# A change to a kernel

A Trainium2 kernel in raw Bass. Each change is traced through the code before it is run; then its result is given, and at the end why.

## The inputs

From the reference program:

~~~python
D_MODEL = 1024
BATCH = 1
SEQ = 512
DEPTH = 2
ATT_HEADS = 8
ATT_KV_HEADS = 2
HEAD_DIM = 64
WINDOW = 128
ROT_DIM = HEAD_DIM // 4
ROPE_THETA = 500000.0
SGU_GROUPS = 8
SGU_GROUP_DIM = 64
CHUNK = 128
CONV_WIDTH = 3
CONV_DIM = D_MODEL
D_FF = 2816
PLE_DIM = 256
N_EVEN = (DEPTH + 1) // 2
N_ODD = DEPTH // 2
ALPHA = (2 * DEPTH) ** 0.25
BETA = (8 * DEPTH) ** -0.25
LN_EPS = 1e-5
Q_W = ATT_HEADS * HEAD_DIM
KV_W = ATT_KV_HEADS * HEAD_DIM
SGU_W = SGU_GROUPS * SGU_GROUP_DIM
AB_IN = Q_W + 2 * KV_W + 2 * SGU_W
AB_OUT = Q_W + SGU_W
kernel_name = "hybrid_gmlp_swa_shortconv_deepnorm"
_drawn_inputs = setup_inputs
def setup_inputs(seed: int = 0) -> dict:
    key = jax.random.key(seed)
    ks = jax.random.split(key, 24)
    nrm = jax.random.normal
    f32 = jnp.float32
    x = nrm(ks[0], (BATCH, SEQ, D_MODEL), f32)
    p = nrm(ks[1], (DEPTH, BATCH, SEQ, PLE_DIM), f32)
    offset = jax.random.randint(ks[2], (BATCH, 1), 0, 4096, dtype=jnp.int32)
    positions = offset + jnp.arange(SEQ, dtype=jnp.int32)[None, :]
    ln_g = 1.0 + 0.02 * nrm(ks[3], (DEPTH, 3, D_MODEL), f32)
    ln_b = 0.02 * nrm(ks[4], (DEPTH, 3, D_MODEL), f32)
    ffn_w_gate = nrm(ks[5], (DEPTH, 2, D_MODEL, D_FF), f32) * D_MODEL ** -0.5
    ffn_w_up = nrm(ks[6], (DEPTH, 2, D_MODEL, D_FF), f32) * D_MODEL ** -0.5
    ffn_w_down = nrm(ks[7], (DEPTH, 2, D_FF, D_MODEL), f32) * (D_FF ** -0.5 * BETA)
    ab_w_in = nrm(ks[8], (N_EVEN, D_MODEL, AB_IN), f32) * D_MODEL ** -0.5
    ab_sinks = nrm(ks[9], (N_EVEN, ATT_HEADS), f32)
    sgu_ln_g = 1.0 + 0.02 * nrm(ks[10], (N_EVEN, SGU_W), f32)
    sgu_ln_b = 0.02 * nrm(ks[11], (N_EVEN, SGU_W), f32)
    sgu_w_s = nrm(ks[12], (N_EVEN, SGU_GROUPS, CHUNK, CHUNK), f32) * CHUNK ** -0.5
    sgu_b_s = 1.0 + 0.1 * nrm(ks[13], (N_EVEN, SGU_GROUPS, CHUNK), f32)
    ab_w_out = nrm(ks[14], (N_EVEN, AB_OUT, D_MODEL), f32) * (AB_OUT ** -0.5 * BETA)
    sc_w_in = nrm(ks[15], (N_ODD, D_MODEL, 3 * CONV_DIM), f32) * D_MODEL ** -0.5
    sc_conv_w = nrm(ks[16], (N_ODD, CONV_WIDTH, CONV_DIM), f32) * CONV_WIDTH ** -0.5
    sc_w_out = nrm(ks[17], (N_ODD, CONV_DIM, D_MODEL), f32) * (CONV_DIM ** -0.5 * BETA)
    ple_w_proj = nrm(ks[18], (DEPTH, PLE_DIM, D_MODEL), f32) * PLE_DIM ** -0.5
    ple_w_gate = nrm(ks[19], (DEPTH, D_MODEL, D_MODEL), f32) * D_MODEL ** -0.5
    return {"x": x, "p": p, "positions": positions, "ln_g": ln_g, "ln_b": ln_b,
            "ffn_w_gate": ffn_w_gate, "ffn_w_up": ffn_w_up, "ffn_w_down": ffn_w_down,
            "ab_w_in": ab_w_in, "ab_sinks": ab_sinks, "sgu_ln_g": sgu_ln_g, "sgu_ln_b": sgu_ln_b,
            "sgu_w_s": sgu_w_s, "sgu_b_s": sgu_b_s, "ab_w_out": ab_w_out,
            "sc_w_in": sc_w_in, "sc_conv_w": sc_conv_w, "sc_w_out": sc_w_out,
            "ple_w_proj": ple_w_proj, "ple_w_gate": ple_w_gate}
def setup_inputs(seed=0):
    import zlib
    import numpy as np
    out = dict(_drawn_inputs(seed))
    spreads = {}
    factors = {'ab_sinks': 8.0, 'sgu_ln_g': 8.0, 'sgu_ln_b': 8.0, 'sgu_b_s': 3.789}
    for name, (base, spread) in spreads.items():
        noise = np.random.default_rng([zlib.crc32(name.encode()), seed]).standard_normal(out[name].shape)
        drawn = base * np.exp(spread * noise) if base else spread * noise
        out[name] = __import__('jax').numpy.asarray(drawn.astype(out[name].dtype))
    for name, factor in factors.items():
        out[name] = (out[name] * factor).astype(out[name].dtype)
    return out
~~~

## The kernel

This version passes the check below. Parts that the changes do not touch are left out, as marked.

~~~python
from contextlib import ExitStack
import concourse.bass as bass
import numpy as np
from concourse import mybir
F32 = mybir.dt.float32
F32R = mybir.dt.float32r
I32 = mybir.dt.int32
ALU = mybir.AluOpType
ACT = mybir.ActivationFunctionType
AX = mybir.AxisListType
P = 128
T = 512
TH = T // 2
D = 1024
DT = D // P
# ... lines 16 to 20 left out
RING = 4
SLAB = 8 * P
HEADS, KV_HEADS, HEAD_DIM = 8, 2, 64
QT = HEADS * HEAD_DIM // P
BLOCKS = T // P
# ... lines 26 to 37 left out
def plan_slabs():
    first, aux_only, n = {}, set(), 0
    for layer in range(DEPTH):
# ... lines 41 to 57 left out
def split_two_pi():
    c1 = float(np.floor(TWO_PI * 2.0 ** 9) / 2.0 ** 9)
    rest = TWO_PI - c1
    scale = 2.0 ** (11 - np.floor(np.log2(rest)))
    c2 = float(np.floor(rest * scale) / scale)
    return c1, c2, float(TWO_PI - c1 - c2)
def build_program(nc, xT, pT, positions, ln_gb, w_up, w_down8, w_down6, w_mix0, w_mix1, w_ple,
                  sinks, sgu_gb, sgu_wT, sgu_b, conv_w, consts, outT):
    FIRST, AUX_ONLY, N_SLABS = plan_slabs()
    def uses(n):
        return sum(1 for m in range(n % RING, n, RING) if m not in AUX_ONLY)
    ctx = ExitStack()
    with ctx:
        def sb(name, shape, dt=F32):
            return ctx.enter_context(nc.sbuf_tensor(name, shape, dt))
        def sem(name):
            return ctx.enter_context(nc.semaphore(name))
# ... lines 75 to 77 left out
        xf = sb("xf", [P, DT * T])
# ... lines 79 to 83 left out
        sum_z, sum_q = sb("sum_z", [P, T]), sb("sum_q", [P, T])
        square = sb("square", [P, 2, T])
# ... lines 86 to 98 left out
        stats6 = sb("stats6", [P, BLOCKS, 6])
        stats2 = sb("stats2", [P, BLOCKS, 2])
# ... lines 101 to 103 left out
        scratch = sb("scratch", [P, 14080])
# ... lines 105 to 113 left out
        v_act = carve(BLOCKS * T)
# ... lines 115 to 125 left out
        bank = [ctx.enter_context(nc.psum_tensor(f"bank{b}", [P, T], F32)) for b in range(8)]
        loaded = [sem(f"loaded{s}") for s in range(RING)]
        const_loaded = sem("const_loaded")
        x_loaded = [sem(f"x_loaded{c}") for c in range(len(X_CHUNKS))]
        head_loaded = [[sem(f"head_loaded{c}_{s}") for s in range(HEAD)] for c in range(2)]
        head_hi, head_lo = sem("head_hi"), sem("head_lo")
        p_loaded = sem("p_loaded")
        hi_ready, lo_ready, slab_done = sem("hi_ready"), sem("lo_ready"), sem("slab_done")
        bank_read = [sem(f"bank_read{b}") for b in range(RING)]
        h_hi_ready, h_lo_ready = sem("h_hi_ready"), sem("h_lo_ready")
        x_hi_ready, x_lo_ready = sem("x_hi_ready"), sem("x_lo_ready")
        p_hi_ready, p_lo_ready = sem("p_hi_ready"), sem("p_lo_ready")
        const_ready = sem("const_ready")
        pool_chain, dve_chain, act_chain = sem("pool_chain"), sem("dve_chain"), sem("act_chain")
# ... lines 140 to 147 stand in the diff
        spread_ready, normed_ready, xf_ready = sem("spread_ready"), sem("normed_ready"), sem("xf_ready")
        ple_done, ple_read, mixed_in = sem("ple_done"), sem("ple_read"), sem("mixed_in")
        angle_ready, table_ready = sem("angle_ready"), sem("table_ready")
        rot_done, rot_ready = sem("rot_done"), sem("rot_ready")
        v_turned, vz_ready = sem("v_turned"), sem("vz_ready")
        scores_done, scores_read, max_ready, exp_ready = (
            sem("scores_done"), sem("scores_read"), sem("max_ready"), sem("exp_ready"))
        probs_ready, turned, probsT_ready, pv_done = (
            sem("probs_ready"), sem("turned"), sem("probsT_ready"), sem("pv_done"))
        gelu_v, v_var, v_std, v_scaled, v_normed = (
            sem("gelu_v"), sem("v_var"), sem("v_std"), sem("v_scaled"), sem("v_normed"))
        gelu_u, spatial_done, spatial_read, sgu_ready = (
            sem("gelu_u"), sem("spatial_done"), sem("spatial_read"), sem("sgu_ready"))
        conv_m = sem("conv_m")
        out_stored = sem("out_stored")
        def tile(buf, k):
            return buf[:, bass.ds(k * T, T)] if not isinstance(k, int) else buf[:, k * T:(k + 1) * T]
        H_BEFORE, count = {}, 0
        for layer in range(DEPTH):
# ... lines 167 to 175 left out
        WHOLE, FIRST_HALF, SECOND_HALF = None, 0, 1
        CHAIN = [5 * (norm // 3) + 2 * (norm % 3) for norm in range(3 * DEPTH)]
        def halved(layer, which):
            return 2 * layer + which
        def part_of(part, width=T):
# ... lines 181 to 192 left out
        def _(sp):
# ... lines 194 to 199 left out
            def load_x(c):
                d0, d1 = X_CHUNKS[c]
                sp.dma_start(xf[:, d0 * T:d1 * T], xT[:, d0:d1, :].rearrange("p d t -> p (d t)")).then_inc(x_loaded[c], 16)
# ... lines 203 to 303 left out
        def _(act):
# ... lines 305 to 311 left out
            for c, (k0, k1) in enumerate(PIECES):
                for j in range(HEAD):
                    act.wait_ge(head_loaded[c][j] if c < 2 else loaded[j], 16)
                    nc.scalar.activation(w_hi[:, j, k0 * P:k1 * P], raw[:, j, k0 * P:k1 * P],
                                         ACT.Copy).then_inc(head_hi if c < 2 else hi_ready, 1)
                split_chunk(c + 1)
            act.wait_ge(loaded[HEAD], 16)
            nc.scalar.activation(w_hi[:, HEAD, :], raw[:, HEAD, :], ACT.Copy).then_inc(hi_ready, 1)
# ... lines 320 to 327 left out
            def warm(func):
                nc.scalar.activation(warm_tile[:, 1:2], mean_col[:, 0:1], func)
            def refill(n, i=0):
                m = n + RING
                if m < N_SLABS:
                    act.wait_ge(loaded[m % RING], 16 * (m // RING + 1) + 16 * i)
                    nc.scalar.activation(w_hi[:, m % RING, :], raw[:, m % RING, :], ACT.Copy).then_inc(hi_ready, 1)
            act.wait_ge(const_ready, 5)
            warm(ACT.Silu)
            def up_pair(n, jj, hc, h_tile, i=0):
                b = n % RING
                act.wait_ge(slab_done, n + 1 + RING * i)
                nc.scalar.activation(gate[:, jj, :], bank[b][:, :], ACT.Silu).then_inc(bank_read[b], 1)
                refill(n, i)
                act.wait_ge(slab_done, n + 2 + RING * i)
                refill(n + 1, i)
                act.wait_ge(bank_read[(n + 1) % RING], uses(n + 1) + 1 + i)
                nc.scalar.activation(h_tile, inner[:, jj, :], ACT.Copy).then_inc(h_hi_ready, 1)
            def ffn(layer, half, o_hi):
                for g, ft in enumerate(FT_GROUPS):
# ... lines 348 to 351 left out
                    if g < 2:
                        n = FIRST["down", layer, half, g]
                        with act.Fori(0, DT // RING) as i:
                            for j in range(RING):
                                act.wait_ge(slab_done, n + j + 1 + RING * i)
# ... lines 357 to 362 left out
                    if half == 1 and g == 0:
                        act.wait_ge(p_loaded, 16 * (layer + 1))
                        nc.scalar.activation(p_hi[:, :], p_raw, ACT.Copy).then_inc(p_hi_ready, 1)
            def final_products(norm, n0, part):
                warm(ACT.Sqrt)
                for d in range(DT):
# ... lines 369 to 372 left out
                    act.wait_ge(bank_read[n % RING], uses(n) + 1)
                    nc.scalar.activation(square[:, d % 2, cols], tile(xf, d)[:, cols],
                                         ACT.Square).then_inc(square_ready, 1)
                    if d < DT - 1:
                        refill(n)
            def deviation(norm, part, scale):
                c = CHAIN[norm] + (part or 0)
                cols = part_of(part, BLOCKS)
                act.wait_ge(var_ready, c + 1)
                nc.scalar.activation(small[:, 8:12][:, cols], small[:, 4:8][:, cols], ACT.Sqrt,
                                     bias=eps[:, scale:scale + 1]).then_inc(std_ready, 1)
            def gain_and_bias(norm, d, hi, part, signals):
                c, g0 = norm * DT + d, 3 * DEPTH * DT
                for dst, signal in ((tile_part(hi, d, part), signals[0]), (tile_part(xf, d, part), signals[1])):
                    nc.scalar.activation(dst, temp[:, d % 2, part_of(part)], ACT.Identity, scale=gb[:, c:c + 1],
                                         bias=gb[:, g0 + c:g0 + c + 1]).then_inc(signal, 1)
# ... lines 389 to 394 stand in the diff
                    act.wait_ge(normed_ready, norm * DT + d + 1)
                    gain_and_bias(norm, d, hi, WHOLE, (x_hi_ready, xf_ready))
                    extra(d)
            def normalise_halves(layer, which, scale, hi, next_func, n7):
                norm, hn = 3 * layer + which, halved(layer, which)
                deviation(norm, FIRST_HALF, scale)
                act.wait_ge(slab_done, n7 + 1)
                refill(n7)
                act.wait_ge(second_read, hn + 1)
                nc.scalar.activation(square[:, 1, TH:T], tile(xf, DT - 1)[:, TH:T],
                                     ACT.Square).then_inc(second_square, 1)
                for d in range(DT):
                    act.wait_ge(first_normed, hn * DT + d + 1)
# ... lines 408 to 414 left out
            def attention_mixer(o_hi):
                m0, h0 = FIRST["mix", 0], H_BEFORE["mix", 0]
                def take(n, dst, func=ACT.Copy):
                    act.wait_ge(slab_done, n + 1)
                    nc.scalar.activation(dst, bank[n % RING][:, :], func).then_inc(bank_read[n % RING], 1)
                def exps(u):
# ... lines 421 to 428 left out
                    nc.scalar.activation(sm[:, par, 8:10], sm[:, par, 4:6], ACT.Exp).then_inc(act_chain, 1)
                    act.wait_ge(act_chain, 3 * u + 3)
                    nc.scalar.activation(warm_tile[:, 2:3], mean_col[:, 0:1], ACT.Copy).then_inc(exp_ready, 1)
                def turned_out(u):
# ... lines 433 to 438 left out
                    nc.scalar.activation(dst, src, ACT.Copy).then_inc(probsT_ready, 1)
                def att_out(n):
                    act.wait_ge(pv_done, QT * (n + 1))
                    dst = o_hi[:, 0:QT * T].rearrange("p (j t) -> p j t", j=QT)[:, :, n * P:(n + 1) * P]
                    src = bank[7][:, :].rearrange("p (j t) -> p j t", j=QT)
                    nc.scalar.activation(dst, src, ACT.Copy).then_inc(h_hi_ready, 1)
                for j in range(QT):
                    take(m0 + j, tile(q, j))
                    refill(m0 + j)
                take(m0 + 4, square[:, 0, :])
                refill(m0 + 4)
                for w in range(STEPS):
                    n = m0 + 5 + w
# ... lines 452 to 462 stand in the diff
                        act.wait_ge(slab_done, n + 1)
                        refill(n)
                    if w == 0:
                        act.wait_ge(v_turned, 1)
                        act.wait_ge(const_ready, 7)
                        vz4 = vz.rearrange("p (g n c) -> p g n c", g=2, n=BLOCKS)
                        src = bank[6][:, :].rearrange("p (n c) -> p n c", n=BLOCKS)
                        for g in range(2):
                            c = slice(g * HEAD_DIM, (g + 1) * HEAD_DIM)
                            nc.scalar.activation(vz4[:, g, :, c], src[:, :, c], ACT.Copy).then_inc(vz_ready, 1)
                    for u in (2 * w, 2 * w + 1):
                        if 2 <= u < UNITS + 2:
# ... lines 475 to 481 stand in the diff
                    if w >= 3 and w % 2 == 1:
                        att_out((w - 3) // 2)
                    if w == UNITS // 2:
                        for j in range(4):
                            act.wait_ge(bank_read[(m0 + 10 + j) % RING], uses(m0 + 10 + j) + 1)
                            nc.scalar.activation(tile(u_act, j), tile(u_act, j),
                                                 ACT.Gelu_apprx_tanh).then_inc(gelu_u, 1)
                for j in range(4):
                    act.wait_ge(sgu_ready, j + 1)
                    nc.scalar.activation(tile(o_hi, QT + j), inner[:, j % 2, :], ACT.Copy).then_inc(h_hi_ready, 1)
            def conv_mixer(o_hi):
                m0 = FIRST["mix", 1]
                def gate_and_z(n, i=0):
                    for jj in range(2):
                        g = n + 2 * jj
                        act.wait_ge(slab_done, g + 1 + RING * i)
                        act.wait_ge(bank_read[(g + 1) % RING], uses(g + 1) + i)
                        nc.scalar.activation(gate[:, jj, :], bank[g % RING][:, :],
                                             ACT.Copy).then_inc(bank_read[g % RING], 1)
                        refill(g, i)
                        act.wait_ge(slab_done, g + 2 + RING * i)
# ... lines 503 to 506 left out
                with act.Fori(0, DT // RING) as i:
                    for j in range(RING):
                        act.wait_ge(slab_done, n + j + 1 + RING * i)
                        refill(n + j, i)
                        act.wait_ge(bank_read[(n + j) % RING], uses(n + j) + 1 + i)
                        nc.scalar.activation(tile(o_hi, RING * i + j), inner[:, j % 2, :],
                                             ACT.Copy).then_inc(h_hi_ready, 1)
            def ple_step(layer):
                pp0 = FIRST["ple_proj", layer]
                def take(p):
                    if p % 4 == 3:
                        act.wait_ge(slab_done, pp0 + p // 4 + 1)
                    else:
                        act.wait_ge(ple_done, 6 * layer + 3 * (p // 4) + p % 4 + 1)
# ... lines 521 to 534 stand in the diff
                return after_last, extra
            def ple_gates(layer, o_hi):
                n0 = FIRST["ple_gate", layer]
                for d in range(DT):
                    n = n0 + d
                    act.wait_ge(slab_done, n + 1)
                    if d >= 2:
                        act.wait_ge(mixed_in, DT * layer + d - 1)
                    nc.scalar.activation(gate[:, d % 2, :], bank[n % RING][:, :],
                                         ACT.Sigmoid).then_inc(bank_read[n % RING], 1)
# ... lines 545 to 547 left out
                    if layer == 0:
                        act.wait_ge(mixed_in, DT * layer + d + 1)
                        nc.scalar.activation(tile(o_hi, d), tile(xf, d), ACT.Copy).then_inc(x_hi_ready, 1)
            for layer in range(DEPTH):
# ... lines 552 to 562 left out
                after_last, extra = ple_step(layer)
# ... lines 564 to 569 left out
        def _(dve):
            chain = [0]
            def link(ins):
                chain[0] += 1
                ins.then_inc(dve_chain, 1)
                dve.wait_ge(dve_chain, chain[0])
            def refill(n, i=0):
                m = n + RING
                if m < N_SLABS:
                    dve.wait_ge(hi_ready, m + 1 + RING * i)
                    nc.vector.tensor_tensor(w_lo[:, m % RING, :], raw[:, m % RING, :],
                                            w_hi[:, m % RING, :].bitcast(F32), ALU.subtract).then_inc(lo_ready, 1)
# ... lines 582 to 591 left out
            def up_pair(n, jj, hc, o_hi, o_lo, k, i=0):
                refill(n, i)
                dve.wait_ge(bank_read[n % RING], uses(n) + 1 + i)
                dve.wait_ge(slab_done, n + 2 + RING * i)
                b = (n + 1) % RING
                nc.vector.tensor_tensor(inner[:, jj, :], gate[:, jj, :], bank[b][:, :],
                                        ALU.mult).then_inc(bank_read[b], 1)
# ... lines 599 to 602 left out
            def add_into(z, product, first, scale):
                if first:
                    return nc.vector.scalar_tensor_tensor(out=z, in0=z, scalar=scale, in1=product,
                                                          op0=ALU.mult, op1=ALU.add)
                return nc.vector.tensor_tensor(z, z, product, ALU.add)
            def add_product(n, z, first, scale, i=0):
                b = n % RING
                dve.wait_ge(slab_done, n + 1 + RING * i)
                add_into(z, bank[b][:, :], first, scale).then_inc(bank_read[b], 1)
            def angles():
# ... lines 613 to 630 left out
                nc.vector.tensor_scalar(turns, turns, -1.0, float(np.pi / 2), ALU.mult, ALU.add).then_inc(angle_ready, 1)
# ... lines 632 to 649 left out
            def final_products(norm, n0, first, scale, part):
                for d in range(DT):
                    z = tile(xf, d)
                    if d == DT - 1 and part is FIRST_HALF:
                        dve.wait_ge(first_product, halved(norm // 3, norm % 3) + 1)
                        b = (n0 + d) % RING
                        add_into(z[:, 0:TH], bank[b][:, 0:TH], first, scale).then_inc(bank_read[b], 1)
# ... lines 657 to 659 left out
                    if 1 <= d < DT - 1:
                        dve.wait_ge(bank_read[(n0 + d) % RING], uses(n0 + d) + 1)
                        nc.vector.tensor_tensor(sum_z[:, :], tile(xf, 0) if d == 1 else sum_z[:, :], z,
                                                ALU.add).then_inc(sums_ready, 1)
                        dve.wait_ge(square_ready, DT * norm + d + 1)
                        nc.vector.tensor_tensor(sum_q[:, :], square[:, 0, :] if d == 1 else sum_q[:, :],
                                                square[:, d % 2, :], ALU.add).then_inc(sums_ready, 1)
# ... lines 667 to 679 left out
            def variance(norm, part):
                c = CHAIN[norm] + (part or 0)
                mean, mean2, var = (columns_of(first, part) for first in (16, 0, 4))
                dve.wait_ge(mean_ready, c + 1)
                if part is SECOND_HALF:
                    dve.wait_ge(meansq_ready, c + 1)
# ... lines 686 to 689 left out
                dve.wait_ge(meansq_ready, c + 1)
# ... lines 691 to 697 left out
            def norm_tile(norm, d, part, xf_signal, xf_count, signal):
# ... lines 699 to 702 left out
                if d >= 2:
                    dve.wait_ge(xf_signal, xf_count + d - 1)
                link(nc.vector.tensor_tensor(t, tile_part(xf, d, part), spread_bank(0, part), ALU.subtract))
                if d == 0:
                    dve.wait_ge(spread_ready, 2 * c + 2)
                nc.vector.tensor_tensor(t, t, spread_bank(1, part), ALU.mult).then_inc(signal, 1)
# ... lines 709 to 719 stand in the diff
            def normalise_halves(layer, which, n7, first, scale):
                norm, hn = 3 * layer + which, halved(layer, which)
# ... lines 722 to 731 stand in the diff
                for d in range(DT):
                    norm_tile(norm, d, SECOND_HALF, xf_ready, norm * DT, normed_ready)
                    if d == 2:
                        refill(n7)
            def attention_mixer(o_hi, o_lo):
                m0, h0 = FIRST["mix", 0], H_BEFORE["mix", 0]
                def rotate(r, src):
                    b = bank[4 + r % 2]
                    if r < QT:
                        dve.wait_ge(bank_read[(m0 + r) % RING], uses(m0 + r) + 1)
                    link(nc.vector.tensor_tensor(temp[:, 0, :], src, cos, ALU.mult))
                    dve.wait_ge(rot_done, r + 1)
                    link(nc.vector.tensor_tensor(temp[:, 1, :], b[:, :], sin, ALU.mult))
                    if r < QT:
                        nc.vector.tensor_tensor(src, temp[:, 0, :], temp[:, 1, :], ALU.add).then_inc(rot_ready, 1)
                        dve.wait_ge(rot_ready, r + 1)
                    else:
                        for g in range(2):
                            rows = slice(g * HEAD_DIM, (g + 1) * HEAD_DIM)
                            nc.vector.tensor_tensor(kz[rows, g * T:(g + 1) * T], temp[rows, 0, :],
                                                    temp[rows, 1, :], ALU.add).then_inc(rot_ready, 1)
                def mask_and_max(u):
# ... lines 754 to 758 left out
                    nc.vector.scalar_tensor_tensor(
                        out=view, in0=src, scalar=-HEAD_DIM ** -0.5,
                        in1=mask[:, lo:2 * P].unsqueeze(1).broadcast_to([P, 2, 2 * P - lo]),
                        op0=ALU.mult, op1=ALU.add).then_inc(scores_read, 1)
# ... lines 763 to 767 left out
                def normalise_probs(u):
# ... lines 769 to 773 left out
                    for g in range(2):
                        c = slice(g * 2 * P + lo, (g + 1) * 2 * P)
                        e = tile(probs, par)[:, c]
                        ins = nc.vector.tensor_scalar(e, e, sm[:, par, 10 + g:11 + g], None, ALU.mult)
                        if g == 0:
                            link(ins)
                    ins.then_inc(probs_ready, 1)
# ... lines 781 to 799 left out
                def spatial(j):
                    for cp in range(2):
                        dve.wait_ge(spatial_done, 2 * j + cp + 1)
                        for g in range(2):
                            rows = slice(g * HEAD_DIM, (g + 1) * HEAD_DIM)
                            src = bank[4 + cp][rows, :].rearrange("p (c k) -> p c k", c=2)[:, :, g * P:(g + 1) * P]
                            dst = temp[rows, j % 2, cp * 2 * P:(cp + 1) * 2 * P].rearrange("p (c k) -> p c k", c=2)
                            bias = spatial_bias[rows, j * P:(j + 1) * P].unsqueeze(1).broadcast_to([HEAD_DIM, 2, P])
                            nc.vector.tensor_tensor(dst, src, bias, ALU.add).then_inc(spatial_read, 1)
                    dve.wait_ge(spatial_read, 4 * j + 4)
                    dve.wait_ge(gelu_u, j + 1)
                    nc.vector.tensor_tensor(inner[:, j % 2, :], temp[:, j % 2, :], tile(u_act, j),
                                            ALU.mult).then_inc(sgu_ready, 1)
                def spatial_low(j):
                    dve.wait_ge(h_hi_ready, h0 + BLOCKS + j + 1)
# ... lines 815 to 843 stand in the diff
                        spatial(0)
                spatial(1)
                for j in range(4):
                    spatial_low(j)
                    if j + 2 < 4:
                        spatial(j + 2)
            def conv_mixer(o_hi, o_lo):
                m0, h0 = FIRST["mix", 1], H_BEFORE["mix", 1]
                for s in range(2):
                    link(nc.vector.memset(zpad[:, s * (T + 2):s * (T + 2) + 2], 0.0))
                base = chain[0]
                with dve.Fori(0, DT // 2) as i:
                    for jj in range(2):
# ... lines 857 to 859 left out
                        dve.wait_ge(bank_read[n % RING], uses(n) + 1 + i)
                        dve.wait_ge(slab_done, n + 2 + RING * i)
                        z0 = jj * (T + 2)
                        nc.vector.tensor_tensor(zpad[:, z0 + 2:z0 + 2 + T], gate[:, jj, :], bank[b][:, :],
                                                ALU.mult).then_inc(bank_read[b], 1)
                        refill(n + 1, i)
                        dve.wait_ge(bank_read[b], uses(n + 1) + 1 + i)
# ... lines 867 to 871 left out
                        for tap in range(3):
                            z = zpad[:, z0 + tap:z0 + tap + T]
                            wt = taps[:, jj, tap:tap + 1]
                            if tap == 0:
                                ins = nc.vector.tensor_scalar(y, z, wt, None, ALU.mult)
                            else:
                                ins = nc.vector.scalar_tensor_tensor(out=y, in0=z, scalar=wt, in1=y,
                                                                     op0=ALU.mult, op1=ALU.add)
                            ins.then_inc(dve_chain, 1)
# ... lines 881 to 883 left out
                with dve.Fori(0, DT // RING) as i:
                    for j in range(RING):
                        b = (n + j) % RING
                        k = RING * i + j
                        dve.wait_ge(slab_done, n + j + 1 + RING * i)
                        nc.vector.tensor_tensor(inner[:, j % 2, :], tile(conv_y, k), bank[b][:, :],
                                                ALU.mult).then_inc(bank_read[b], 1)
# ... lines 891 to 894 left out
            def ple_gates(layer):
                n0 = FIRST["ple_gate", layer]
                for d in range(DT):
                    n = n0 + d
                    dve.wait_ge(bank_read[n % RING], uses(n) + 1)
# ... lines 900 to 902 left out
                    nc.vector.tensor_tensor(tile(xf, d), tile(xf, d), temp[:, d % 2, :],
                                            ALU.add).then_inc(mixed_in, 1)
# ... lines 905 to 921 left out
        def _(pe):
# ... lines 923 to 927 left out
            def wait_slab(n, i=0):
                pe.wait_ge(lo_ready, n + 1 + RING * i)
                if uses(n) > 0:
                    pe.wait_ge(bank_read[n % RING], uses(n) + i)
            def slab(n, hi, lo, tiles=DT, i=0, ready=None, midway=None):
                wait_slab(n, i)
                for k in range(tiles):
                    if midway is not None and k == tiles - 2:
                        midway()
                    if ready is not None:
                        pe.wait_ge(h_lo_ready, ready(k))
                    last = three_passes(bank[n % RING][:, :], n % RING, slice(k * P, (k + 1) * P),
                                        tile(hi, k), tile(lo, k), k == 0, k == tiles - 1)
                last.then_inc(slab_done, 1)
            def slabs_by_tile(n, signals, ready, hi, lo, hooks={}, part=WHOLE):
# ... lines 943 to 946 left out
                for k in range(DT + 1):
# ... lines 948 to 962 left out
                    if k > 0:
                        pe.wait_ge(signals[1], ready(k - 1))
                        for m in range(n, n + HEAD):
                            s, c = m % RING, slice((k - 1) * P, k * P)
                            last = nc.tensor.matmul(bank[s][:, cols], w_hi[:, s, c], tile_part(lo, k - 1, part),
                                                    start=False, stop=(k == DT))
                            if k == DT and part is not FIRST_HALF:
                                last.then_inc(slab_done, 1)
            def slabs_by_half(layer, which, n, hi, lo):
                norm, refresh = 3 * layer + which, X_OF[layer, which]
                m = n + HEAD
                def filler(weights, x_part, part, k, start=False, stop=False):
# ... lines 975 to 983 stand in the diff
                        pe.wait_ge(bank_read[m % RING], uses(m))
                    if k > 0:
                        filler(w_hi, hi, FIRST_HALF, k - 1, start=(k == 1))
                    if k > 1:
                        filler(w_hi, lo, FIRST_HALF, k - 2)
                slabs_by_tile(n, (first_hi, first_lo), lambda k: DT * halved(layer, which) + k + 1, hi, lo,
                              {k: (lambda k=k: step(k)) for k in range(1, DT + 1)}, FIRST_HALF)
                filler(w_hi, lo, FIRST_HALF, DT - 1)
                slabs_by_tile(n, X_SPLIT, lambda k: DT * refresh + k + 1, hi, lo, {}, SECOND_HALF)
# ... lines 993 to 999 left out
                last.then_inc(slab_done, 1)
            def ffn(layer, half, refresh, x, o):
                for g, ft in enumerate(FT_GROUPS):
# ... lines 1003 to 1020 left out
                    with pe.Fori(0, DT // RING) as i:
                        for j in range(RING):
                            slab(n + j, *o, tiles=ft, i=i, ready=(lambda k: h + k + 1) if j == 0 else None)
            def add_statistics(src, which, part, start, stop):
                cols = part_of(part)
                for tb in range((cols.stop - cols.start) // P):
                    c = cols.start + tb * P
                    last = nc.tensor.matmul(statistics_bank(which, part)[:, tb:tb + 1], src[:, c:c + P],
                                            mean_col[:, 0:1], start=start and tb == 0, stop=stop,
                                            skip_group_check=True)
                return last
            def add_sums(norm, part):
# ... lines 1033 to 1051 stand in the diff
                                 start=True, stop=True).then_inc(spread_ready, 1)
            def keep_warm(count, n):
                pe.wait_ge(bank_read[n % RING], uses(n) + 1)
                for _ in range(count):
                    nc.tensor.matmul(bank[n % RING][:, :], warm_rhs[:, 0:P], warm_rhs[:, :], start=True, stop=True)
            def last_slab(norm, n7, hi, lo, tiles=DT):
                slab(n7, hi, lo, tiles=tiles, midway=lambda: add_sums(norm, WHOLE))
            def last_slab_halves(norm, n7, hi, lo, tiles=DT):
                wait_slab(n7)
                hooks = {(1, 1): lambda: add_sums(norm, FIRST_HALF),
                         (1, 2): lambda: finish_mean(norm, n7, FIRST_HALF),
                         (1, 3): lambda: finish_meansq(norm, FIRST_HALF),
                         (1, tiles - 1): lambda: spread(norm, 0, FIRST_HALF)}
                for part, b in ((FIRST_HALF, n7 % RING), (SECOND_HALF, 4)):
                    for k in range(tiles):
                        if (part, k) in hooks:
                            hooks[part, k]()
                        last = three_passes(bank[b][:, part_of(part)], n7 % RING, slice(k * P, (k + 1) * P),
# ... lines 1070 to 1079 stand in the diff
                (last_slab if part is WHOLE else last_slab_halves)(norm, n + DT - 1, hi, lo, tiles)
            def attention_mixer(x, o):
                m0, h0 = FIRST["mix", 0], H_BEFORE["mix", 0]
                vz4 = vz.rearrange("p (g n c) -> p g n c", g=2, n=BLOCKS)
                def rotate(r):
                    n = m0 + r
                    pe.wait_ge(bank_read[n % RING], uses(n) + 1)
                    if r >= 2:
                        pe.wait_ge(rot_ready, r - 1)
                    src = tile(q, r) if r < QT else square[:, 0, :]
                    nc.tensor.matmul(bank[4 + r % 2][:, :], rotT, src, start=True, stop=True).then_inc(rot_done, 1)
                def turn_v():
                    pe.wait_ge(bank_read[(m0 + 5) % RING], uses(m0 + 5) + 1)
                    for n in range(BLOCKS):
                        last = nc.tensor.transpose(bank[6][:, n * P:(n + 1) * P], gate[:, 0, n * P:(n + 1) * P], ident)
                    last.then_inc(v_turned, 1)
                def sgu_v_slab(r):
                    n = m0 + 6 + r
                    if r == 0:
                        for tb in range(BLOCKS):
                            pe.wait_ge(bank_read[(n + tb) % RING], uses(n + tb))
# ... lines 1101 to 1111 left out
                    last.then_inc(slab_done, 1)
                def scores(u):
                    n, j = u // QT, u % QT
                    if u == 0:
                        pe.wait_ge(rot_ready, QT + 2)
# ... lines 1117 to 1136 left out
                def weighted_values(u):
# ... lines 1138 to 1142 left out
                    for g, kb in parts:
                        c = slice((2 * g + kb) * P, (2 * g + kb + 1) * P)
                        last = nc.tensor.matmul(bank[7][:, j * P:(j + 1) * P], vz4[:, g, n - 1 + kb, :],
                                                tile(probsT, u % 2)[:, c], start=(g, kb) == parts[0],
                                                stop=(g, kb) == parts[-1])
                    last.then_inc(pv_done, 1)
                slabs_by_half(0, 0, m0, *x)
                rotate(0)
                rotate(1)
# ... lines 1152 to 1158 stand in the diff
                            pe.wait_ge(spatial_read, 4 * (j - 1) + 2 * cp + 2)
                        for cc in range(2):
                            c = 2 * cp + cc
                            last = nc.tensor.matmul(bank[4 + cp][:, cc * 2 * P:(cc + 1) * 2 * P],
                                                    v_act[:, c * T + j * P:c * T + (j + 1) * P],
                                                    spatial[:, 2 * j * P:(2 * j + 2) * P], start=True, stop=True)
                        last.then_inc(spatial_done, 1)
                for w in range(STEPS):
# ... lines 1167 to 1175 stand in the diff
                        if 2 <= u < UNITS + 2:
# ... lines 1177 to 1182 stand in the diff
                        spatial_product(0)
                spatial_product(1)
                spatial_product(2)
                n = FIRST["mix_out", 0]
                slabs_by_tile(n, H_SPLIT, lambda k: h0 + BLOCKS + max(0, k - QT + 1), *o,
                              {QT: lambda: spatial_product(3)})
                for d in range(3, DT - 1):
                    slab(n + d, *o)
# ... lines 1191 to 1199 left out
            def ple_products(layer, half_slab, p):
# ... lines 1201 to 1211 left out
                last.then_inc(slab_done if p == 3 else ple_done, 1)
# ... lines 1213 to 1255 left out
    for layer in range(DEPTH):
# ... lines 1257 to 1307 left out
~~~

## The check

Each version is built for the chip and then run in the instruction-level simulator with its race detector on. The run must end, and the outputs must be finite and agree with the reference within bounds. A version can fail by a data race, a semaphore race, a deadlock, NaN or inf, wrong values, a read of memory that it has not written, or a refusal by the build. The simulator fills memory that was never written with NaN and refuses most reads of bytes that still belong to an earlier tile.

## Change 1, to the kernel above

~~~diff
--- before.py
+++ after.py
@@ -140,8 +140,8 @@
         square_ready, sums_ready = sem("square_ready"), sem("sums_ready")
         mean_ready, meansq_ready = sem("mean_ready"), sem("meansq_ready")
         mean2_ready = sem("mean2_ready")
-        first_product, second_read, second_square = (
-            sem("first_product"), sem("second_read"), sem("second_square"))
+        first_product, second_read, second_square, second_sums = (
+            sem("first_product"), sem("second_read"), sem("second_square"), sem("second_sums"))
         first_normed, first_xf, first_hi, first_lo = (
             sem("first_normed"), sem("first_xf"), sem("first_hi"), sem("first_lo"))
         var_ready, std_ready, diag_ready = sem("var_ready"), sem("std_ready"), sem("diag_ready")
@@ -389,6 +389,7 @@
             def normalise(layer, which, scale, hi, next_func, extra):
                 norm = 3 * layer + which
                 deviation(norm, WHOLE, scale)
+                extra(-2)
                 warm(next_func)
                 extra(-1)
                 for d in range(DT):
@@ -452,11 +453,7 @@
                     if w == 0:
                         take(n, gate[:, 0, :])
                     if w == 4:
-                        act.wait_ge(slab_done, n + 1)
-                        for tb in range(BLOCKS):
-                            b = (m0 + 6 + tb) % RING
-                            nc.scalar.activation(tile(v_act, tb), bank[b][:, :],
-                                                 ACT.Gelu_apprx_tanh).then_inc(bank_read[b], 1)
+                        take(n, tile(v_act, 0))
                     if 5 <= w < 9:
                         take(n, tile(u_act, w - 5))
                     if w < 9:
@@ -475,7 +472,15 @@
                             turned_out(u - 2)
                         if u < UNITS:
                             exps(u)
-                    if w == 6:
+                    if w == 4:
+                        act.wait_ge(bank_read[n % RING], uses(n) + 1)
+                        nc.scalar.activation(tile(v_act, 0), tile(v_act, 0), ACT.Gelu_apprx_tanh).then_inc(gelu_v, 1)
+                        for tb in range(1, BLOCKS):
+                            b = (m0 + 6 + tb) % RING
+                            nc.scalar.activation(tile(v_act, tb), bank[b][:, :],
+                                                 ACT.Gelu_apprx_tanh).then_inc(bank_read[b], 1)
+                        warm(ACT.Exp)
+                    if w == 5:
                         act.wait_ge(v_var, 1)
                         nc.scalar.activation(sgu_std[:, :], stats2[:, :, 1], ACT.Sqrt,
                                              bias=eps[:, 0:1]).then_inc(v_std, 1)
@@ -521,14 +526,15 @@
                     nc.scalar.activation(tile(ple, p), bank[4 + p % 2][:, :], ACT.Copy).then_inc(ple_read, 1)
                 def after_last():
                     take(0)
-                    take(1)
                 def extra(d):
+                    if d == -2:
+                        take(1)
                     if d == -1:
                         take(2)
                         take(3)
                     if 0 <= d < 4:
                         take(4 + d)
-                    if d == 1:
+                    if d == 0:
                         refill(pp0)
                     if d == 4:
                         refill(pp0 + 1)
@@ -709,11 +715,11 @@
             def normalise(layer, which, n7):
                 norm = 3 * layer + which
                 variance(norm, WHOLE)
+                refill(n7)
                 inverse_deviation(norm, WHOLE)
                 for d in range(DT):
                     norm_tile(norm, d, WHOLE, xf_ready, norm * DT, normed_ready)
                     if d == 2:
-                        refill(n7)
                         refill(n7 + 1)
                     if d == 4:
                         refill(n7 + 2)
@@ -722,10 +728,17 @@
                 variance(norm, FIRST_HALF)
                 inverse_deviation(norm, FIRST_HALF)
                 dve.wait_ge(slab_done, n7 + 1)
-                add_into(tile(xf, DT - 1)[:, TH:T], bank[4][:, TH:T], first, scale).then_inc(second_read, 1)
+                z7 = tile(xf, DT - 1)[:, TH:T]
+                add_into(z7, bank[4][:, TH:T], first, scale).then_inc(second_read, 1)
                 for d in range(DT):
                     norm_tile(norm, d, FIRST_HALF, first_xf, hn * DT, first_normed)
-                    if d == 1:
+                    if d == 0:
+                        dve.wait_ge(second_read, hn + 1)
+                        nc.vector.tensor_tensor(sum_z[:, TH:T], sum_z[:, TH:T], z7, ALU.add).then_inc(second_sums, 1)
+                        dve.wait_ge(second_square, hn + 1)
+                        nc.vector.tensor_tensor(sum_q[:, TH:T], sum_q[:, TH:T], square[:, 1, TH:T],
+                                                ALU.add).then_inc(second_sums, 1)
+                    if d == 2:
                         variance(norm, SECOND_HALF)
                     if d == 4:
                         inverse_deviation(norm, SECOND_HALF)
@@ -815,29 +828,31 @@
                     nc.vector.tensor_tensor(tile(o_lo, QT + j), inner[:, j % 2, :], tile(o_hi, QT + j).bitcast(F32),
                                             ALU.subtract).then_inc(h_lo_ready, 1)
                 for w in range(STEPS):
-                    if w < 9:
-                        refill(m0 + 5 + w)
-                    if w == 7:
+                    if w == 5:
+                        dve.wait_ge(gelu_v, 1)
+                        for tb in range(BLOCKS):
+                            if tb > 0:
+                                b = (m0 + 6 + tb) % RING
+                                dve.wait_ge(bank_read[b], uses(m0 + 6 + tb) + 1)
+                            link(nc.vector.bn_stats(stats6[:, tb, :], tile(v_act, tb)))
+                            ins = nc.vector.bn_aggr(stats2[:, tb, :], stats6[:, tb, :])
+                            if tb < BLOCKS - 1:
+                                link(ins)
+                        ins.then_inc(v_var, 1)
+                    if w == 6:
                         dve.wait_ge(v_std, 1)
                         link(nc.vector.reciprocal(sgu_rstd[:, :], sgu_std[:, :]))
                         for tb in range(BLOCKS):
                             v = tile(v_act, tb)
                             nc.vector.tensor_scalar(v, v, stats2[:, tb, 0:1], sgu_rstd[:, tb:tb + 1],
                                                     ALU.subtract, ALU.mult).then_inc(v_scaled, 1)
+                    if w < 9:
+                        refill(m0 + 5 + w)
                     if w < UNITS // 2:
                         mask_and_max(2 * w)
                         mask_and_max(2 * w + 1)
                         normalise_probs(2 * w)
                         normalise_probs(2 * w + 1)
-                    if w == 5:
-                        for tb in range(BLOCKS):
-                            b = (m0 + 6 + tb) % RING
-                            dve.wait_ge(bank_read[b], uses(m0 + 6 + tb) + 1)
-                            link(nc.vector.bn_stats(stats6[:, tb, :], tile(v_act, tb)))
-                            ins = nc.vector.bn_aggr(stats2[:, tb, :], stats6[:, tb, :])
-                            if tb < BLOCKS - 1:
-                                link(ins)
-                        ins.then_inc(v_var, 1)
                     if w >= 3 and w % 2 == 1:
                         att_out((w - 3) // 2)
                     if w == UNITS // 2:
@@ -975,9 +990,11 @@
                     return nc.tensor.matmul(bank[m % RING][:, part_of(part)], weights[:, m % RING, k * P:(k + 1) * P],
                                             tile_part(x_part, k, part), start=start, stop=stop)
                 def step(k):
-                    if k == 4:
+                    if k == 2:
+                        second_statistics(layer, which)
+                    if k == 5:
                         spread(norm, 0, SECOND_HALF)
-                    if k == 6:
+                    if k == 7:
                         spread(norm, 1, SECOND_HALF)
                     if k == 1:
                         pe.wait_ge(hi_ready, m + 1)
@@ -1033,19 +1050,18 @@
                 pe.wait_ge(const_ready, 5)
                 pe.wait_ge(sums_ready, 12 * norm + 12)
                 add_statistics(sum_z[:, :], 0, part, True, False)
-                add_statistics(sum_q[:, :], 1, part, part is not SECOND_HALF, False)
+                add_statistics(sum_q[:, :], 1, part, True, False)
             def finish_mean(norm, n7, part):
-                if part is SECOND_HALF:
-                    pe.wait_ge(second_read, halved(norm // 3, norm % 3) + 1)
-                else:
-                    pe.wait_ge(bank_read[n7 % RING], uses(n7) + 1)
+                pe.wait_ge(bank_read[n7 % RING], uses(n7) + 1)
                 add_statistics(tile(xf, DT - 1), 0, part, False, True).then_inc(mean_ready, 1)
             def finish_meansq(norm, part):
-                if part is SECOND_HALF:
-                    pe.wait_ge(second_square, halved(norm // 3, norm % 3) + 1)
-                else:
-                    pe.wait_ge(square_ready, DT * (norm + 1))
+                pe.wait_ge(square_ready, DT * (norm + 1))
                 add_statistics(square[:, 1, :], 1, part, False, True).then_inc(meansq_ready, 1)
+            def second_statistics(layer, which):
+                pe.wait_ge(second_sums, 2 * halved(layer, which) + 1)
+                add_statistics(sum_z[:, :], 0, SECOND_HALF, True, True).then_inc(mean_ready, 1)
+                pe.wait_ge(second_sums, 2 * halved(layer, which) + 2)
+                add_statistics(sum_q[:, :], 1, SECOND_HALF, True, True).then_inc(meansq_ready, 1)
             def spread(norm, which, part=WHOLE):
                 pe.wait_ge(diag_ready, 2 * (CHAIN[norm] + (part or 0)) + which + 1)
                 nc.tensor.matmul(spread_bank(which, part), ones[:, :], square[:, which, part_of(part)],
@@ -1070,10 +1086,7 @@
                                             tile_part(hi, k, part), tile_part(lo, k, part), k == 0, k == tiles - 1)
                     last.then_inc(first_product if part == FIRST_HALF else slab_done, 1)
                 spread(norm, 1, FIRST_HALF)
-                add_sums(norm, SECOND_HALF)
-                finish_mean(norm, n7, SECOND_HALF)
-                finish_meansq(norm, SECOND_HALF)
-                keep_warm(2, n7 - 1)
+                keep_warm(4, n7 - 1)
             def final_slabs(norm, n, hi, lo, tiles, ready, part):
                 for j in range(DT - 1):
                     slab(n + j, hi, lo, tiles=tiles, ready=ready if j == 0 else None)
@@ -1152,7 +1165,6 @@
                 slab(m0 + 4, *x)
                 rotate(2)
                 rotate(3)
-                rotate(4)
                 def spatial_product(j):
                     for cp in range(2):
                         if j > 0:
@@ -1167,9 +1179,7 @@
                     if 1 <= w < 5:
                         sgu_v_slab(w - 1)
                     elif w < 9:
-                        slab(m0 + 5 + w, *x)
-                    if w == 0:
-                        turn_v()
+                        slab(m0 + 5 + w, *x, midway=(lambda: rotate(QT)) if w == 0 else None)
                     for u in (2 * w, 2 * w + 1):
                         if u < UNITS:
                             scores(u)
@@ -1177,6 +1187,8 @@
                             turn_probs(u - 2)
                         if u >= 4:
                             weighted_values(u - 4)
+                    if w == 0:
+                        turn_v()
                     if w == UNITS // 2:
                         pe.wait_ge(v_normed, BLOCKS)
                         pe.wait_ge(scores_read, UNITS)
~~~

### Trace

1. The hunks, in order.
 - Semaphores: `second_sums` is new.
 - ACT `normalise`: `extra(-2)` after `deviation`.
 - ACT w == 4: the four Gelu drains become `take(n, tile(v_act, 0))`, then after the `exps` an in-place Gelu on tile 0 (`gelu_v`), drains for tb 1..3 and a warm-up. The Sqrt moves from w 6 to w 5.
 - `ple_step`: `take(1)` moves to `extra(-2)`, `refill(pp0)` to d == 0.
 - DVE `normalise`: `refill(n7)` moves before `inverse_deviation`.
 - DVE `normalise_halves`: adds the second halves into `sum_z` and `sum_q`; second variance at d == 2.
 - DVE attention: statistics move earlier in w 5, scaling to w 6, refill below both.
 - PE: `step` indices, `second_statistics`, `add_sums` start flag, `keep_warm(4)`, `rotate(QT)` midway, `turn_v` after the scores.

2. `second_sums`: two increments per half norm, both by DVE. PE waits for `2 * halved(layer, which) + 1` and `+ 2`: 1 and 2 at hn = 0, 3 and 4 at hn = 1. One engine increments, in order, so the counts fit.

3. Are the new DVE adds ordered with their sources? `add_into(z7, ...)` signals `second_read`; DVE waits `hn + 1` before `sum_z[:, TH:T] + z7`. The square is written by ACT, which signals `second_square`; DVE waits `hn + 1`. Older writes to the sums are covered because DVE passed `mean_ready` for the first half, which PE signals only after `sums_ready, 12 * norm + 12`. PE reads columns 0:TH for the first half, which are disjoint from TH:T. A later overwrite of the sums follows `variance(norm, SECOND_HALF)`, which waits for `mean_ready` and `meansq_ready`. These accesses are ordered.

4. Can `start=True` on both second statistics lose the mean? The old flag was false for the second one, which suggests a shared bank. The Trainium skill's PSUM page says that the first matmul of a group clears written bits over the bank, not data. The mean has no later accumulation now, so its data stays. `start and tb == 0` leaves tb 1 with a clear bit, so it overwrites. DVE reads only after `if part is SECOND_HALF: dve.wait_ge(meansq_ready, c + 1)`, so it does not meet PE in that bank.

5. Does the halves loop form a cycle? DVE at d 0 waits for ACT's square, which precedes ACT's `first_normed` loop. PE's `step(2)` needs DVE d 0; DVE's variance at d 2 needs `step(2)`. `step(5)` needs the diagonal made at d 2, and `step(7)` the one made at d 4. ACT's second `deviation` lies in lines left out, so its place cannot be checked; the printed lines show no cycle.

6. `refill(n7)` on DVE waits for `hi_ready`, from an ACT refill whose line is left out. ACT's `refill(pp0)` at d == 0 follows `take(3)`, which waits for `slab_done, pp0 + 1`, so `w_hi` is free. `take(1)` is only later; `ple_read` still guards bank 5, and the PE order of the products is left out.

7. ACT at w = 4. The loop has `n = m0 + 5 + w`, so n = m0 + 9. The new line `take(n, tile(v_act, 0))` waits for `slab_done` m0 + 10, then reads `bank[n % RING]`, increments that bank's `bank_read` and writes tile 0. Which bank holds block 0? The removed lines say `b = (m0 + 6 + tb) % RING` for `tile(v_act, tb)`. With m0 = 0 modulo 4 the four blocks sit in banks 2, 3, 0, 1. The take reads bank (m0 + 9) % 4 = 1, which is block 3, not block 0. For any other m0 the banks turn together and the difference stays 3.

8. The remaining lines of w = 4. `act.wait_ge(bank_read[n % RING], uses(n) + 1)` is met by the take itself. The in-place Gelu runs on block 3's data in tile 0. The loop `for tb in range(1, BLOCKS)` drains (m0 + 7), (m0 + 8), (m0 + 9) modulo 4, which are banks 3, 0, 1. Totals at w = 4 against the old code: bank 2 receives 0 increments instead of 1, bank 3 one, bank 0 one, bank 1 two. Nothing printed reads bank (m0 + 6) % 4 in block 0's stead, and tile 0 never receives block 0.

9. Who needs the missing increment? At w = 5 PE reaches `slab(m0 + 5 + w, ...)` = slab m0 + 10, and `wait_slab` requires `bank_read[n % RING]` to reach `uses(n)`. `uses(m0 + 10)` counts slabs m0 + 6, m0 + 2 and earlier ones of the same bank, leaving out aux-only ones. Could m0 + 6 be aux-only? The old DVE code waited for `uses(m0 + 6) + 1` on this bank and the old drain incremented it; were it excluded, the later `uses(n) + 1` waits on that bank would all be met one use early. It is therefore counted, and the semaphore stands at `uses(m0 + 10) - 1`.

10. Can another engine supply the increment? The next one for that bank is ACT's `take(m0 + 10, tile(u_act, 0))` at w = 5, which first waits for `slab_done, m0 + 11`, the very slab PE cannot start. ACT stops there, after w = 4 ended. DVE's next work is the w = 5 refill and masks, which depend on ACT and PE. The cycle is PE slab m0 + 10 → `bank_read` → ACT take → `slab_done` → PE, on every schedule.

11. Is anything met sooner? DVE at w = 5 waits `gelu_v`, then for tb 3 `bank_read[b]` at `uses(m0 + 9) + 1`, which the take already met. The Gelu that writes tile 3 makes the second increment, so `bn_stats` on tile 3 is not strictly ordered after it. By the formulas in the Trainium skill's VectorE page (ScalarE from PSUM 172 + 512 cycles, about 570 ns), the tb 3 Gelu ends about 1.7 µs after `gelu_v`, while DVE does three linked stats and aggregate pairs before tb 3. The read would most likely come late enough, with the semaphore already past its second increment. This is an exposed order, but a possible fault rather than a certain one.

12. Remaining attention moves. `rotate(QT)` midway waits for `bank_read` of slab m0 + 4, incremented by `take(m0 + 4, square[:, 0, :])`, and for `rot_ready` 3; `turn_v` still precedes ACT's `v_turned` wait in w = 0. The w = 6 scaling waits for `v_std`, now made in w = 5. These hold.

13. Weighing. The wrong bank index in the take leaves one ring bank unacknowledged, which stops PE, then ACT and DVE, on every schedule. The loose order on tile 3 may be reported earlier by the race detector. Wrong values in tile 0 would follow only if the run ended. The forecast is a hang, with a data race as the alternative.

Verdict before the run: it deadlocks (chance of passing: 3 in 100).

### Result

The version failed with a data race.

~~~text
RaceCondition: Single-core race (core 0)
READ(scratch) without proper synchronization with prior op WRITE(scratch) which is Activation instruction #260, but this READ is only synchronized with Activation instructions through #259.
Prior Instruction I-2401 : ACT Activation out=[dt.float32@scratch_set+7680:[[14080, 128], [1, 512]]] in=[dt.float32@bank1_set:[[512, 128], [1, 512]], 0, 1, 0] func=ActivationFunctionType.Gelu_apprx_tanh  update:S[bank_read1]++1
Current Instruction I-4690 : DVE BNStats wait:S[bank_read1]>=20 out=[dt.float32@stats6_set+18:[[24, 128], [1, 6]]] in=[dt.float32@scratch_set+7680:[[14080, 128], [1, 512]]]  update:S[dve_chain]++1
~~~

## Trying a fix

Steps 7, 8 and 11 found this. The `take` at m0 + 9 raises bank 1, so `S[bank_read1]>=20` is met before the Gelu I-2401 (Activation #260) writes tile 3, which BNStats I-4690 reads. Block 0 needs index m0 + 6, after slab m0 + 9.

~~~diff
--- before.py
+++ after.py
@@ -454,5 +454,6 @@
                         take(n, gate[:, 0, :])
                     if w == 4:
-                        take(n, tile(v_act, 0))
+                        act.wait_ge(slab_done, n + 1)
+                        take(m0 + 6, tile(v_act, 0))
                     if 5 <= w < 9:
                         take(n, tile(u_act, w - 5))
@@ -474,5 +475,5 @@
                             exps(u)
                     if w == 4:
-                        act.wait_ge(bank_read[n % RING], uses(n) + 1)
+                        act.wait_ge(bank_read[(m0 + 6) % RING], uses(m0 + 6) + 1)
                         nc.scalar.activation(tile(v_act, 0), tile(v_act, 0), ACT.Gelu_apprx_tanh).then_inc(gelu_v, 1)
                         for tb in range(1, BLOCKS):
~~~

Each of the four banks now gets one increment: block 0 from the copy, blocks 1 to 3 from their Gelus. The `bn_stats` wait for tile 3 is then met only by its own write, and slab m0 + 10 finds its bank released. The in-place wait had to follow, or ACT would wait for its own later drain. What remains is a second fault in the moved PLE takes or in the refills, parts of which are left out. Chance of passing: 84 in 100.

The patched version passed the check.

The run passed, so the race is gone and the second fault that the forecast feared in the PLE takes or refills did not show; the patched version was not run on a chip. The patch cures the fault. The copy, the early release of block 0's bank and the in-place Gelu all stay, and no overlap is given up. The `slab_done` wait inside `take` is already met and adds no order. Neither hunk was tested alone.

## Why change 1 failed

The rule, from the code and the race report: a counted wait orders a read only if the increment that meets it is the writer's own, or cannot come before the write has finished. Before the change, the bank of m0 + 6 + tb got one increment at w = 4, from the very Gelu that wrote tile tb, and DVE's `uses(m0 + 6 + tb) + 1` could be met by nothing earlier. The patched version restores that for tb 1 to 3, while `gelu_v` covers tile 0.

On a chip. The fault does harm there too: the wait permits an early read, tile 0 holds block 3, and by the printed counts PE would stall for the bank of m0 + 6 (not run).

The trace in hindsight. Steps 7 and 8 found the wrong bank and the two increments. Step 11 then set the race aside: "The read would most likely come late enough, with the semaphore already past its second increment." A likely time orders nothing, and the check looks for order.

Step 10 sent DVE to "the w = 5 refill and masks", although the diff puts the `bn_stats` block above both. All its waits (`gelu_v`, then the three banks) are met without slab m0 + 10, so DVE reaches the unordered read even while PE is stuck. Step 13 should have ranked this first.

The hang of steps 9 and 10 follows from the counts, but the race stopped the run first. The patched version has neither it nor the wrong block in tile 0, since bank (m0 + 6) % RING is drained and incremented again.

To carry over. When a drain is replaced by a helper that derives its bank from the slab number, recount every increment of each bank's semaphore and name which one meets each wait. A read whose only guard is a threshold that an increment from before the write can meet is a race whatever the timing, and it comes before a hang if the writing and the reading engine both get there unblocked.
